# A change to a kernel

A Trainium2 kernel in Tile for eight cores. Each change is traced through the code before it is run; then its result is given, and at the end why.

## The inputs

From the reference program:

~~~python
D_MODEL = 1024
BATCH = 1
SEQ = 256
DEPTH = 1
HEAD_DIM = 64
NSA_KV_GROUPS = 2
NSA_HEADS = (D_MODEL // 2) // HEAD_DIM
NSA_HPG = NSA_HEADS // NSA_KV_GROUPS
NSA_WIDTH = NSA_HEADS * HEAD_DIM
NSA_BRANCHES = 3
CMP_BLOCK = 32
CMP_STRIDE = 16
CMP_HIDDEN = 256
SEL_BLOCK = 64
SEL_TOPN = 16
WINDOW = 512
DIFF_QK_DIM = 64
DIFF_V_DIM = 2 * DIFF_QK_DIM
DIFF_HEADS = (D_MODEL - NSA_WIDTH) // DIFF_V_DIM
DIFF_WIDTH = DIFF_HEADS * DIFF_V_DIM
MIX_WIDTH = NSA_WIDTH + DIFF_WIDTH
N_ATTN_HEADS = NSA_HEADS + DIFF_HEADS
OFF_NSA_KV = NSA_WIDTH
OFF_NSA_GATE = OFF_NSA_KV + NSA_BRANCHES * 2 * NSA_KV_GROUPS * HEAD_DIM
OFF_DIFF_Q = OFF_NSA_GATE + NSA_HEADS * NSA_BRANCHES
OFF_DIFF_K = OFF_DIFF_Q + DIFF_HEADS * 2 * DIFF_QK_DIM
OFF_DIFF_V = OFF_DIFF_K + DIFF_HEADS * 2 * DIFF_QK_DIM
IN_COLS = OFF_DIFF_V + DIFF_WIDTH
REL_BUCKETS = 32
REL_MAX_DIST = 128
PEER_HEADS = 8
PEER_NKEYS = 128
PEER_EXPERTS = PEER_NKEYS ** 2
PEER_TOPK = 16
PEER_QDIM = 256
QBLOCK = 128
def setup_float32(seed: int = 0) -> dict:
    key = jax.random.key(0)
    ks = jax.random.split(key, 22)
    f32 = jnp.float32
    L, D = DEPTH, D_MODEL
    def nrm(k, shape, sd):
        return sd * jax.random.normal(k, shape, f32)
    return {
        'x': nrm(ks[0], (BATCH, SEQ, D), 1.0),
        'c': nrm(ks[1], (BATCH, D), 1.0),
        'rel_bias': nrm(ks[2], (REL_BUCKETS, N_ATTN_HEADS), 0.5),
        'ada_w': nrm(ks[3], (L, D, 6 * D), 0.5 * D ** -0.5),
        'ada_b': nrm(ks[4], (L, 6 * D), 0.02),
        'norm1_g': 1.0 + nrm(ks[5], (L, D), 0.02),
        'norm2_g': 1.0 + nrm(ks[6], (L, D), 0.02),
        'w_in': nrm(ks[7], (L, D, IN_COLS), D ** -0.5),
        'w_out': nrm(ks[8], (L, MIX_WIDTH, D), MIX_WIDTH ** -0.5),
        'cmp_pos': nrm(ks[9], (L, 2, CMP_BLOCK, HEAD_DIM), 0.02),
        'cmp_w1': nrm(ks[10], (L, 2, CMP_BLOCK * HEAD_DIM, CMP_HIDDEN), (CMP_BLOCK * HEAD_DIM) ** -0.5),
        'cmp_w2': nrm(ks[11], (L, 2, CMP_HIDDEN, HEAD_DIM), CMP_HIDDEN ** -0.5),
        'lam_q1': nrm(ks[12], (L, DIFF_QK_DIM), 0.1),
        'lam_k1': nrm(ks[13], (L, DIFF_QK_DIM), 0.1),
        'lam_q2': nrm(ks[14], (L, DIFF_QK_DIM), 0.1),
        'lam_k2': nrm(ks[15], (L, DIFF_QK_DIM), 0.1),
        'diff_subln_g': 1.0 + nrm(ks[16], (L, DIFF_V_DIM), 0.02),
        'peer_wq': nrm(ks[17], (L, D, PEER_HEADS * PEER_QDIM), D ** -0.5),
        'peer_sub_keys': nrm(ks[18], (L, 2, PEER_NKEYS, PEER_QDIM // 2), (PEER_QDIM // 2) ** -0.5),
        'peer_u': nrm(ks[19], (L, PEER_EXPERTS, D), D ** -0.5),
        'peer_v': nrm(ks[20], (L, PEER_EXPERTS, D), 1.0),
        'final_g': 1.0 + nrm(ks[21], (D,), 0.02),
    }
def setup_float32(seed=0):
    import zlib
    import numpy as np
    out = dict(_drawn_inputs(seed))
    spreads = {}
    factors = {'norm1_g': 4.566,
     'cmp_pos': 22.009,
     'lam_q1': 2.972,
     'lam_q2': 21.916,
     'diff_subln_g': 19.554,
     'final_g': 7.544,
     'norm2_g': 3.745}
    for name, (base, spread) in spreads.items():
        noise = np.random.default_rng([zlib.crc32(name.encode()), seed]).standard_normal(out[name].shape)
        drawn = base * np.exp(spread * noise) if base else spread * noise
        out[name] = __import__('jax').numpy.asarray(drawn.astype(out[name].dtype))
    for name, factor in factors.items():
        out[name] = (out[name] * factor).astype(out[name].dtype)
    return out
def setup_inputs():
    return {k: jnp.asarray(v).astype(jnp.bfloat16) for k, v in setup_float32(0).items()}
~~~

## The kernel

This version passes the check below. Parts that the changes do not touch are left out, as marked.

~~~python
import math
import ml_dtypes
import numpy as np
import concourse.bass as bass
from concourse import mybir
A = mybir.AluOpType
F = mybir.ActivationFunctionType
X = mybir.AxisListType.X
BF = mybir.dt.bfloat16
F32 = mybir.dt.float32
I32 = mybir.dt.int32
CORES = ("core_a", "core_b", "hbm")
NEG = -1e30
def input_shard_spec():
    return {
        "c": (None, CORES),
        "ada_w": (None, CORES, None),
        "peer_u": (None, CORES, None),
        "peer_v": (None, CORES, None),
    }
def _consts():
    c = np.zeros((128, 128 * 4 + 2 + 512), np.float32)
# ... lines 23 to 35 left out
def _codes():
    t = [(a << 4) | b for a in range(2) for b in range(16)]
    t += [(a << 4) | b for a in (2, 3) for b in range(5)]
    t += [(a << 4) | b for a in range(4, 16) for b in range(3)]
    row = np.concatenate([np.arange(128), np.arange(128), np.array(t)]).astype(np.int32)
    return np.broadcast_to(row, (128, row.size)).copy()
LAM_INIT = 0.8 - 0.6 * math.exp(-0.3 * 0)
def kernel(tc, ins, outs):
    with tc.manual_schedule():
        _body(tc, ins, outs[0])
def _body(tc, ins, out):
    nc = tc.nc
    V, S, G, T, SY = nc.vector, nc.scalar, nc.gpsimd, nc.tensor, nc.sync
    mm = T.matmul
    cst = nc.inline_tensor(_consts(), name="cst")
    cstu = nc.inline_tensor(_codes(), name="cstu")
    gate = nc.dram_tensor("gate", [16, 1], F32)
    gateb = nc.dram_tensor("gateb", [16, 1], BF)
    dd = nc.dram_tensor("dtoep", [12, 512], BF)
    with tc.sbuf_pool(name="sb", bufs=1) as sb, tc.psum_pool(name="pa", bufs=4) as pa, tc.psum_pool(
        name="pb", bufs=2
    ) as pb, tc.psum_pool(name="pt", bufs=2) as ptp, tc.sbuf_pool(name="unp", bufs=2) as unp:
        def st(shape, dt, name, tag=None):
            return sb.tile(shape, dt, name=name, tag=tag or name)
        def PA(shape=(128, 512), dt=F32):
            return pa.tile(list(shape), dt, name="pa")
        def PB(shape=(128, 512), dt=F32):
            return pb.tile(list(shape), dt, name="pb")
        def PT(shape=(128, 1024), dt=BF):
            return ptp.tile(list(shape), dt, name="pt")
        cs = st([128, 514 + 512], BF, "cs")
        ccol = st([128, 1], BF, "ccol")
        xn = st([128, 2, 1024], BF, "xn", "xn")
# ... lines 69 to 71 left out
        S.dma_start(out=cs[:, 0:514], in_=cst[:, 0:514])
        SY.dma_start(out=ccol[:], in_=ins["c"].rearrange("o p -> p o"))
        xv = ins["x"].rearrange("o (j p) d -> p (o j) d", p=128)
        SY.dma_start(out=xn[:, 0], in_=xv[:, 0])
        SY.dma_start(out=ada1[:], in_=ins["ada_w"][0, :, 0:2048])
        SY.dma_start(out=xn[:, 1], in_=xv[:, 1])
        S.preload_act_table_set("natural_log_exp_and_others")
        S.dma_start(out=relx[0:32, :], in_=ins["rel_bias"][:, :])
        S.dma_start(out=cs[:, 514:1026], in_=cst[:, 514:1026])
        pid = SY.partition_id()
        pidG = G.partition_id()
        pidS = S.partition_id()
        ident, anti, iota, ones, vld, Eoh = (
            cs[:, 0:128], cs[:, 128:256], cs[:, 256:384], cs[:, 384:512], cs[:, 512:513], cs[:, 514:1026],
        )
# ... lines 87 to 92 left out
        W = ins["w_in"].rearrange("o (k p) n -> p (o k) n", p=128)
        wa = st([128, 8, 963], BF, "wa", "wa")
# ... lines 95 to 97 left out
        def load_w(dst, n, src):
            SY.dma_start(out=wa[:, :, dst : dst + n], in_=W[:, :, bass.ds(src, n)])
        w1 = st([128, 16, 64], BF, "w1")
        posr = st([16, 128], BF, "posr")
        ada2 = st([128, 4096], BF, "ada2")
        w2 = st([64, 2, 4, 64], BF, "w2")
        xo = st([32, 1024], BF, "xo")
        woN = st([128, 4, 1024], BF, "woN")
        woD = st([128, 4, 1024], BF, "woD")
        wq = st([128, 8, 256], BF, "wq")
        skr = st([128, 2, 128], BF, "skr")
        codes = st([128, 256 + 78], I32, "codes")
        vv = st([128, 16, 1024], BF, "vv")
        U = ins["peer_u"].rearrange("o (n p) d -> p (o n) d", p=128)
        Vd = ins["peer_v"].rearrange("o (n p) d -> p (o n) d", p=128)
        ngate = iter(range(16))
        def hold(ap):
            i = next(ngate)
            SY.dma_start(out=(gate if ap.dtype == F32 else gateb)[i : i + 1, :], in_=ap)
        mod1 = st([128, 8, 16], F32, "mod1")
        mod2 = st([128, 8, 32], F32, "mod2")
        hidA = st([64, 8, 30], BF, "hidA")
        rN = st([128, 8, 32], BF, "rN")
        rD = st([128, 8, 16], BF, "rD")
        H = st([128, 8, 8, 32], BF, "H")
        RT = [st([128, 3, 16], BF, f"RT{j}") for j in range(2)]
        GR = [st([128, 8, 256], BF, f"GR{j}") for j in range(2)]
        rR = [st([128, 8, 128], BF, f"rR{j}") for j in range(2)]
        fin = [st([128, 8, 128], BF, f"fin{j}") for j in range(2)]
        allb = [mod1, mod2, hidA, rN, rD, H, *RT, *GR, *rR, *fin]
        with tc.collective(replica_groups=[list(range(8))], shared_outs=[b[:] for b in allb], sems=len(allb)) as cc:
            sem = iter(cc.sems)
            def xchg(dst, src, **kw):
                s = next(sem)
                n = cc.remote_dma_broadcast_einops(dst, src, remote_sem=s, **kw)
                cc.wait_inc(s, n, acquire=[dst])
# ... lines 134 to 141 left out
            V.reciprocal(ce[:], ce[:])
            sil = st([128, 2], BF, "sil")
            V.tensor_mul(cf[:], ce[:], cf[:])
            V.tensor_copy(sil[:, 0:1], cf[:])
            V.tensor_sub(sil[:, 1:2], cf[:], sil[:, 0:1])
            ss = st([128, 2], F32, "ss")
            junk = st([128, 128], BF, "junk")
            hT = st([128, 8, 256], BF, "hT")
            rstd1 = st([128, 2], F32, "rstd1")
            XP = [PA() for _ in range(4)]
            def rsqrt(dst, src, tmp, scale):
                S.activation(tmp, src, F.Ln, scale=scale, bias=epst[:, 0:1])
                S.activation(dst, tmp, F.Exp, scale=-0.5)
            def xp(k):
                return XP[k // 2][:, (k % 2) * 256 : (k % 2) * 256 + 256]
            def x_half(j):
                S.activation(hT[:, 4 * j : 4 * j + 4].rearrange("p a b -> p (a b)"), xn[:, j], F.Square, accum_out=ss[:, j : j + 1])
                rsqrt(rstd1[:, j : j + 1], ss[:, j : j + 1], ss[:, j : j + 1], 1.0 / 1024)
                dhi = st([128, 128], BF, f"dhi{j}")
                dlo = st([128, 128], BF, f"dlo{j}")
                V.tensor_scalar_mul(dhi[:], ident, rstd1[:, j : j + 1])
                V.scalar_tensor_tensor(out=dlo[:], in0=ident, scalar=rstd1[:, j : j + 1], in1=dhi[:], op0=A.mult, op1=A.subtract)
                return dhi, dlo
            def x_mm(j, d, ks=range(8)):
                for k in ks:
                    for i in range(2):
                        mm(xp(k)[:, j * 128 : (j + 1) * 128], lhsT=xn[:, j, k * 128 : (k + 1) * 128], rhs=d[i][:], start=(i == 0), stop=(i == 1))
            wt = ptp.tile([128, 512], F32, name="pt")
            def warm(n):
                for _ in range(n):
                    mm(wt[:], lhsT=ident, rhs=cs[:, 0:512], start=True, stop=True)
            warm(5)
            d0 = x_half(0)
            x_mm(0, d0, range(4))
            pm = PB()
            for n in range(16):
                mm(pm[:, 2 * n : 2 * n + 2], lhsT=ada1[:, n * 128 : (n + 1) * 128], rhs=sil[:], start=True, stop=True)
            pd = PB()
            mm(pd[0:12, :], lhsT=relx[:], rhs=Eoh[0:33, :], start=True, stop=True)
            dsb = st([12, 512], BF, "dsb")
            m1s = st([128, 16], F32, "m1s")
            V.reduce_sum(m1s[:], pm[:, 0:32].rearrange("p (j h) -> p j h", h=2), axis=X)
            xchg(mod1[:], m1s[:], repeat="R p f -> S p R f")
            x_mm(0, d0, range(4, 8))
            d1 = x_half(1)
            V.tensor_copy(dsb[:], pd[0:12, :])
            G.dma_start(out=dd[:, :], in_=dsb[:])
            bN = st([128, 256], BF, "bN")
            base = dd[bass.ds(pidG, 1), 0:16]
            G.dma_start(out=bN[:], in_=bass.AP(dd, base.offset, [[1, 128], [1, 256]]))
            bD = st([128, 256], BF, "bD")
            base = dd[bass.ds(pidG // 2 + 8, 1), bass.ds((1 - pidG % 2) * 16, 16)]
            G.dma_start(out=bD[:], in_=bass.AP(dd, base.offset, [[32, 8], [1, 16], [1, 256]]))
            lamq = st([128, 4, 64], BF, "lamq")
            for i, n in enumerate(("lam_q1", "lam_k1", "lam_q2", "lam_k2")):
                G.dma_start(out=lamq[:, i, :], in_=ins[n][0, :].partition_broadcast(128))
            pv = PT()
            T.transpose(pv[:, 0:73], vrow[0:73, :], ident[0:73, 0:73])
            vt = st([128, 73], F32, "vt")
            V.tensor_copy(vt[:], pv[:, 0:73])
# ... lines 202 to 206 left out
            x_mm(1, d1)
            warm(4)
            load_w(0, 128, 512 + par * 128)
            hold(m1s[0:1, 0:1])
            SY.dma_start(out=posr[:], in_=ins["cmp_pos"].rearrange("o v (a b) d -> (o v) a (b d)", b=2)[bass.ds(par, 1)].rearrange("v a f -> (v a) f"))
            load_w(128, 64, 768 + g64)
            load_w(192, 64, 1024 + g64)
            SY.dma_start(
                out=w1[:],
                in_=ins["cmp_w1"].rearrange("o v (a p) h -> p (o v) a h", p=128)[:, bass.ds(par, 1), :, bass.ds((pid // 2) * 64, 64)].rearrange("p v a h -> p (v a) h"),
            )
            load_w(256, 64, pid * 64)
            load_w(579, 128, 1816 + d128)
            load_w(707, 128, 1304 + d128)
            load_w(576, 3, 1280 + pid * 3)
            load_w(320, 64, 896 + g64)
            load_w(384, 64, 1152 + g64)
# ... lines 224 to 240 left out
            def xf_(*ks):
                for k in ks:
                    S.activation(xf[:, k], xp(k), F.Identity, scale=a1[:, k : k + 1], bias=shA[:, k : k + 1])
                    if k % 2 == 0:
                        G.tensor_tensor(out=hL[:, k], in0=xf[:, k], in1=hT[:, k], op=A.subtract)
            def proj(c0, n=128, pool=PA, more=False):
                p = pool()
                for k in range(8):
                    mm(p[0:n, 0:256], lhsT=wa[:, k, c0 : c0 + n], rhs=hT[:, k], start=(k == 0), stop=(k == 7 and not more))
                return p
            def proj_lo(p, c0):
                for k in (0, 2, 4, 6, 1, 3, 5, 7):
                    mm(p[:, 0:256], lhsT=wa[:, k, c0 : c0 + 128], rhs=hL[:, k], start=False, stop=(k == 7))
            tok = st([128, 2, 256], BF, "tok")
            p = proj(0, pool=PB)
            S.copy(tok[0:64, 0, :], p[0:64, 0:256])
            V.tensor_copy(tok[64:128, 0, 0:255], p[0:64, 1:256])
            S.copy(tok[0:64, 1, :], p[64:128, 0:256])
            V.tensor_copy(tok[64:128, 1, 0:255], p[64:128, 1:256])
            p = proj(128, pool=PB)
            kT = st([128, 256], BF, "kT")
            S.copy(kT[:], p[:, 0:256])
            xf_(0, 1, 2, 3, 4, 5, 6, 7)
            pp_ = PT()
            T.transpose(pp_[:, 0:16], posr[:], ident[0:16, 0:16])
            posT = st([128, 16], BF, "posT")
            V.tensor_copy(posT[:], pp_[:, 0:16])
            ph = PB()
            for a in range(16):
                mm(ph[0:64, 0:30], lhsT=w1[:, a], rhs=tok[:, :, 2 * a : 2 * a + 225 : 16], start=(a == 0), stop=(a == 15))
            for a in range(16):
                mm(ph[0:64, 32:33], lhsT=w1[:, a], rhs=posT[:, a : a + 1], start=(a == 0), stop=(a == 15))
            p = proj(256, 64, pool=PB)
            qT = st([128, 256], BF, "qT")
            for k in (1, 3):
# ... lines 276 to 282 left out
            V.tensor_scalar(out=hu[:], in0=hu[:], scalar1=0.044715, scalar2=1.0, op0=A.mult, op1=A.add)
            V.tensor_mul(hu[:], hu[:], hx[:])
            V.tensor_scalar_max(hu[:], hu[:], -50.0)
            S.activation(hu[:], hu[:], F.Exp, scale=-2.0 * math.sqrt(2.0 / math.pi))
            V.tensor_scalar_add(hu[:], hu[:], 1.0)
            V.reciprocal(hu[:], hu[:])
            hid = st([64, 30], BF, "hid")
            V.tensor_mul(hid[:], hu[:], hx[:])
            xchg(hidA[:], hid[:], repeat="R p f -> S p R f")
            S.mul(qT[0:64, :], p[0:64, 0:256], 0.125)
            S.mul(qT[64:128, :], p[0:64, 0:256], 0.125)
            pdk = proj(579, 128, PB, True)
            hold(hu[0:1, 0:1])
            un0 = st([128, 2, 1024], BF, "un0", "xn")
            SY.dma_start(out=un0[:], in_=U[:, 0:2])
            SY.dma_start(out=ada2[:], in_=ins["ada_w"][0, :, 2048:6144])
            SY.dma_start(out=xo[:], in_=ins["x"][0, bass.ds(pid * 32, 32), :])
            SY.dma_start(out=woN[:], in_=ins["w_out"][0, 0:512].rearrange("(h p) n -> p h n", p=128))
            SY.dma_start(out=woD[:], in_=ins["w_out"][0, 512:1024].rearrange("(h p) n -> p h n", p=128))
            def maxes(segs, name):
                nm = st([128, len(segs)], F32, name + "m")
                for i, (ap, w) in enumerate(segs):
                    V.tensor_reduce(out=nm[:, i : i + 1], in_=ap, axis=X, op=A.max, negate=True)
                return nm
            def exps(segs, nm, name):
                sm = st([128, len(segs)], F32, name + "s")
                P = []
                for i, (ap, w) in enumerate(segs):
                    pt = st([128, w], BF, f"{name}p{i}")
                    S.activation(pt[:], ap, F.Exp, bias=nm[:, i : i + 1], accum_out=sm[:, i : i + 1])
                    P.append(pt)
                V.reciprocal(sm[:], sm[:])
                return P, sm
            def diag(scal, name):
                d = st([128, 128], BF, name)
                V.tensor_scalar_mul(d[:], ident, scal)
                return d
            def nsa_logits(j):
                w = 128 * (j + 1)
                L = [PA(), PA()]
                for b in range(2):
                    mm(L[b][:, 0:w], lhsT=anti, rhs=bN[:, 128 - 128 * j : 256], start=True, stop=False)
                    mm(L[b][:, 0:w], lhsT=qT[b * 64 : (b + 1) * 64, j * 128 : (j + 1) * 128], rhs=kT[b * 64 : (b + 1) * 64, 0:w], start=False, stop=True)
                return [(L[b][:, 0:w], w) for b in range(2)]
            def nsa_coef(j, sm):
                c = st([128, 2], F32, f"cf{j}")
                V.tensor_mul(c[:], sm[:], gt[:, j, 1:3])
                return [diag(c[:, i : i + 1], f"dn{j}{i}") for i in range(2)]
            def nsa_pt(j, P, dgn):
                pp = PA()
                for b in range(2):
                    for s in range(j + 1):
                        c = b * (j + 1) + s
                        mm(pp[:, c * 128 : (c + 1) * 128], lhsT=P[b][:, s * 128 : (s + 1) * 128], rhs=dgn[b][:], start=True, stop=True)
                pT_ = st([128, 256 * (j + 1)], BF, f"pT{j}")
                S.copy(pT_[:], pp[:, 0 : 256 * (j + 1)])
                return pT_
            def nsa_o(j, pT_):
                for b in range(2):
                    for s in range(j + 1):
                        c = b * (j + 1) + s
                        mm(pN[:, j * 128 : (j + 1) * 128], lhsT=vn[:, s, b * 128 : (b + 1) * 128], rhs=pT_[:, c * 128 : (c + 1) * 128], start=(c == 0), stop=False)
            uT = st([128, 16, 8, 128], BF, "uT")
            un1 = unp.tile([128, 2, 1024], BF, name="un")
            un = [un0[:], un1[:]]
            def u_t(e):
                pu = PT()
                for k in range(8):
                    T.transpose(pu[:, k * 128 : (k + 1) * 128], un[e // 2][:, e % 2, k * 128 : (k + 1) * 128], ident)
                return pu
            def u_e(e, pu, eng):
                dst = uT[:, e].rearrange("p k t -> p (k t)")
                if eng is V:
                    V.tensor_copy(dst, pu[:])
                else:
                    S.copy(dst, pu[:])
            def u_pair(i, ev=None):
                p0, p1 = u_t(2 * i), u_t(2 * i + 1)
                u_e(2 * i, p0, ev or V)
                u_e(2 * i + 1, p1, S)
# ... lines 363 to 387 left out
            kc = st([64, 15], BF, "kc")
            S.copy(kc[:], pk[0:64, bass.ds((pidS // 4) * 15, 15)])
            vc = st([15, 128], BF, "vc")
            for u in range(2):
                S.copy(vc[:, u * 64 : (u + 1) * 64], pk[0:15, bass.ds((pidS // 4) * 64 + 64, 64)])
            lp = st([128, 2, 64], F32, "lp")
            V.tensor_mul(lp[:], lamq[:, 0::2, :], lamq[:, 1::2, :])
            ls = st([128, 2], F32, "ls")
            V.reduce_sum(ls[:], lp[:], axis=X)
            S.activation(ls[:], ls[:], F.Exp)
            nlam = st([128, 1], F32, "nlam")
            V.tensor_sub(nlam[:], ls[:, 1:2], ls[:, 0:1])
            V.tensor_scalar_add(nlam[:], nlam[:], -LAM_INIT)
            LD = [PA(), PA()]
            for m in range(2):
                mm(LD[m][:, 0:256], lhsT=anti, rhs=bD[:], start=True, stop=False)
            for m in range(2):
                mm(LD[m][:, 0:256], lhsT=dqT[m * 64 : (m + 1) * 64].rearrange("p s i -> p (s i)"), rhs=dkT[m * 64 : (m + 1) * 64, :], start=False, stop=True)
            sd = [(LD[m][:, 0:256], 256) for m in range(2)]
            md_ = maxes(sd, "dif")
# ... lines 408 to 410 left out
            for j in range(2):
                p = PA()
                for k in range(8):
                    mm(p[:, 0:259], lhsT=hT[:, k, j * 128 : (j + 1) * 128], rhs=wa[:, k, 320:579], start=(k == 0), stop=(k == 7))
                pvs.append(p)
            PD, smd = exps(sd, md_, "dif")
            V.tensor_mul(smd[:, 1:2], smd[:, 1:2], nlam[:])
            dg = [diag(smd[:, m : m + 1], f"dg{m}") for m in range(2)]
            Lc = PA()
            for j in range(2):
                nb = 7 + 8 * j
                mm(Lc[:, j * 16 : j * 16 + nb], lhsT=anti, rhs=bN[:, 159 - 128 * j : 256 : 16], start=True, stop=False)
                mm(Lc[:, j * 16 : j * 16 + nb], lhsT=qT[0:64, j * 128 : (j + 1) * 128], rhs=kc[:, 0:nb], start=False, stop=True)
            pq = PA()
            for s in range(2):
                for m in range(2):
                    mm(pq[:, s * 128 : (s + 1) * 128], lhsT=PD[m][:, s * 128 : (s + 1) * 128], rhs=dg[m][:], start=(m == 0), stop=(m == 1))
            for j in range(2):
                p = pvs[j]
                V.tensor_scalar_max(gt[:, j], p[:, 256:259], -80.0)
                S.copy(vn[:, j, 256:384], p[:, 128:256])
            S.activation(gt[:], gt[:], F.Exp, scale=-1.0)
            sc = [(Lc[:, j * 16 : j * 16 + 7 + 8 * j], 7 + 8 * j) for j in range(2)]
            pdT = st([128, 256], BF, "pdT")
            V.tensor_copy(pdT[:], pq[:, 0:256])
            mc = maxes(sc, "cm")
            V.tensor_scalar_add(gt[:], gt[:], 1.0)
            V.reciprocal(gt[:], gt[:])
            V.tensor_mul(gt[:, 0, 0:1], gt[:, 0, 0:1], vld)
            pN = PB()
            dg1 = nsa_coef(1, sm1)
            Pc, smc = exps(sc, mc, "cm")
            po = PA()
            for s in range(2):
                mm(po[:, 0:128], lhsT=pdT[:, s * 128 : (s + 1) * 128], rhs=vn[:, s, 256:384], start=(s == 0), stop=(s == 1))
            so = st([128, 1], F32, "so")
            S.activation(junk[:], po[:, 0:128], F.Square, accum_out=so[:])
            rsqrt(so[:], so[:], so[:], 1.0 / 128)
            od = st([128, 128], BF, "od")
            V.tensor_copy(od[:], po[:, 0:128])
            dg0 = nsa_coef(0, sm0)
            dgo = diag(so[:, 0:1], "dgo")
            for j in (0, 1):
                p = pvs[j]
                V.tensor_copy(
                    vn[:, j, 0:256].rearrange("p (b u d) -> p b u d", b=2, u=2),
                    p[:, 0:128].rearrange("p (b d) -> p b d", b=2).unsqueeze(2).to_broadcast([128, 2, 2, 64]),
                )
            pT1 = nsa_pt(1, P1, dg1)
            pz = PA()
            mm(pz[:, 0:128], lhsT=od[:], rhs=dgo[:], start=True, stop=True)
            sD = st([128, 8, 16], BF, "sD")
            V.tensor_scalar_mul(sD[:], pz[:, 0:128].rearrange("p (s i) -> p s i", s=8), subg[:, 0:1])
            xchg(rD[:], sD[:], rearrange="R p S t -> S p R t")
            pT0 = nsa_pt(0, P0, dg0)
            V.tensor_mul(smc[:], smc[:], gt[:, :, 0])
            dgc = [diag(smc[:, j : j + 1], f"dgc{j}") for j in range(2)]
            nsa_o(1, pT1)
            pc_ = PB()
            for j in range(2):
                nb = 7 + 8 * j
                mm(pc_[0:nb, j * 128 : (j + 1) * 128], lhsT=Pc[j][:, 0:nb], rhs=dgc[j][:], start=True, stop=True)
            pTc = st([15, 256], BF, "pTc")
            V.tensor_copy(pTc[0:7, 0:128], pc_[0:7, 0:128])
            V.tensor_copy(pTc[:, 128:256], pc_[0:15, 128:256])
            mm(pN[:, 128:256], lhsT=vc[:, :], rhs=pTc[:, 128:256], start=False, stop=True)
            nsa_o(0, pT0)
            mm(pN[:, 0:128], lhsT=vc[0:7, :], rhs=pTc[0:7, 0:128], start=False, stop=True)
            sN = st([128, 8, 32], BF, "sN")
            S.copy(sN[:].rearrange("p s t -> p (s t)"), pN[:, 0:256])
            xchg(rN[:], sN[:], rearrange="R p S t -> S p R t")
            pm2 = PB()
            for n in range(32):
                mm(pm2[:, 2 * n : 2 * n + 2], lhsT=ada2[:, n * 128 : (n + 1) * 128], rhs=sil[:], start=True, stop=True)
            m2s = st([128, 32], F32, "m2s")
            V.reduce_sum(m2s[:], pm2[:, 0:64].rearrange("p (j h) -> p j h", h=2), axis=X)
            xchg(mod2[:], m2s[:], repeat="R p f -> S p R f")
            pxo = PT()
            for k in range(8):
                T.transpose(pxo[:, k * 32 : (k + 1) * 32], xo[:, k * 128 : (k + 1) * 128], ident[0:32, 0:32])
            xoT = st([128, 8, 32], F32, "xoT")
            V.tensor_copy(xoT[:].rearrange("p k t -> p (k t)"), pxo[:, 0:256])
            u_pair(0)
            def bk(ap, n=32):
                return ap.unsqueeze(2).to_broadcast([128, 8, n])
            def bt(ap, n=32):
                return ap.unsqueeze(1).to_broadcast([128, 8, n])
            unw = st([128, 4, 2, 1024], BF, "unw", "wa")
            un += [unw[:, i] for i in range(4)]
            for i in range(1, 4):
                SY.dma_start(out=un[i], in_=U[:, 2 * i : 2 * i + 2])
            hold(rN[0:1, 0, 0:1])
            SY.dma_start(out=wq[:], in_=ins["peer_wq"].rearrange("o (k p) n -> p (o k) n", p=128)[:, :, bass.ds(pid * 256, 256)])
            SY.dma_start(out=skr[:], in_=ins["peer_sub_keys"].rearrange("o v k d -> k (o v) d"))
            SY.dma_start(out=codes[:], in_=cstu[:, :])
            for i in range(4, 6):
                SY.dma_start(out=un[i], in_=U[:, 2 * i : 2 * i + 2])
            iotaR = st([128, 128, 16], BF, "iotaR", "hT")
            G.tensor_copy(iotaR[:], iota.unsqueeze(2).to_broadcast([128, 128, 16]))
            psk = PT()
            skT = st([128, 2, 128], BF, "skT")
            for p_ in range(2):
                T.transpose(psk[:, p_ * 128 : (p_ + 1) * 128], skr[:, p_], ident)
            V.tensor_copy(skT[:].rearrange("p a b -> p (a b)"), psk[:, 0:256])
            un6 = unp.tile([128, 2, 1024], BF, name="un")
            un7 = st([128, 2, 1024], BF, "un7", "xn")
            un += [un6[:], un7[:]]
            for i in range(6, 8):
                SY.dma_start(out=un[i], in_=U[:, 2 * i : 2 * i + 2])
            rN2 = st([128, 4, 32], BF, "rN2")
            V.tensor_copy(rN2[0:64], rN[0:64, 0::2, :])
            V.tensor_copy(rN2[64:128], rN[64:128, 1::2, :])
            md = st([128, 32], F32, "md")
            V.reduce_sum(md[:], mod2[:].rearrange("p r f -> p f r"), axis=X)
            V.tensor_add(md[:], md[:], bT[:, 16:48])
            gA, shF, gF = md[:, 0:8], md[:, 8:16], md[:, 24:32]
            a2 = st([128, 8], F32, "a2")
            V.tensor_scalar_add(a2[:], md[:, 16:24], 1.0)
            V.tensor_mul(a2[:], a2[:], vt[:, 56:64])
            pw = PB()
            for c in range(8):
                d = pw[:, c * 32 : (c + 1) * 32]
                for h in range(4):
                    mm(d, lhsT=woN[:, h, c * 128 : (c + 1) * 128], rhs=rN2[:, h], start=(h == 0), stop=False)
                for h in range(4):
                    mm(d, lhsT=woD[:, h, c * 128 : (c + 1) * 128], rhs=rD[:, 2 * h : 2 * h + 2].rearrange("p a b -> p (a b)"), start=False, stop=(h == 3))
            u_e(2, u_t(2), S)
            x1 = st([128, 8, 32], F32, "x1")
            V.tensor_mul(x1[:], pw[:, 0:256].rearrange("p (k t) -> p k t", k=8), bk(gA))
            V.tensor_add(x1[:], x1[:], xoT[:])
            def colnorm(xx, name, n):
                sq = st([128, 8, n], BF, name + "q")
                V.tensor_mul(sq[:], xx, xx)
                pn = PB()
                for k in range(8):
                    mm(pn[:, 0:n], lhsT=ones, rhs=sq[:, k], start=(k == 0), stop=(k == 7))
                r = st([128, n], F32, name + "r")
                rsqrt(r[:], pn[:, 0:n], r[:], 1.0 / 1024)
                return r
            r2 = colnorm(x1[:], "n2", 32)
            h2 = st([128, 8, 32], F32, "h2")
            V.tensor_mul(h2[:], x1[:], bk(a2[:]))
            pu3 = u_t(3)
            V.tensor_mul(h2[:], h2[:], bt(r2[:]))
            hs = st([128, 8, 32], BF, "hs")
            V.tensor_add(hs[:], h2[:], bk(shF))
            xchg(H[:], hs[:], repeat="R p k t -> S p R k t")
            u_e(3, pu3, V)
            u_pair(2)
            u_pair(3)
            hold(H[0:1, 7, 7, 31:32])
            for i in range(4):
                SY.dma_start(out=vv[:, 2 * i : 2 * i + 2], in_=Vd[:, 2 * i : 2 * i + 2])
            qp = st([128, 2, 2, 8, 16], BF, "qp")
            for p_ in range(2):
                pq_ = PB()
                for k in range(8):
                    mm(pq_[:, 0:256], lhsT=wq[:, k, p_ * 128 : (p_ + 1) * 128], rhs=H[:, :, k, :], start=(k == 0), stop=(k == 7))
                V.tensor_copy(qp[:, p_].rearrange("p j r i -> p r j i"), pq_[:, 0:256].rearrange("p (r j i) -> p r j i", r=8, j=2))
            act = st([128, 16, 256], BF, "act", "ada2")
            def umm(e2):
                p = PA()
                for i in range(2):
                    for k in range(8):
                        mm(p[:, i * 256 : (i + 1) * 256], lhsT=uT[:, 2 * e2 + i, k], rhs=H[:, :, k, :], start=(k == 0), stop=(k == 7))
                return p
            def gelu(e2, p):
                S.activation(act[:, 2 * e2 : 2 * e2 + 2].rearrange("p a t -> p (a t)"), p[:], F.Gelu_apprx_tanh)
            def uphase(e2):
                gelu(e2, umm(e2))
            iota16 = iota[:, 0:16]
            psb = []
            for j in range(2):
                p = PB()
                for p_ in range(2):
                    mm(p[:, p_ * 128 : (p_ + 1) * 128], lhsT=qp[:, p_, j].rearrange("p r i -> p (r i)"), rhs=skT[:, p_], start=True, stop=True)
                psb.append(p)
            zs = []
            rts_ = []
            def topk(j):
                v16 = st([128, 2, 16], F32, f"v16{j}")
                w_ = st([128, 2, 128], F32, f"w_{j}", ("ada1", "w1")[j])
                w2_ = st([128, 2, 128], F32, f"w2_{j}", ("w2", "xo")[j])
                yield
                V.scalar_tensor_tensor(out=w_[:].rearrange("p a b -> p (a b)").bitcast(I32), in0=psb[j][:, 0:256].bitcast(I32), scalar=-128, in1=codes[:, 0:256], op0=A.bitwise_and, op1=A.bitwise_or)
                for p_ in range(2):
                    yield
                    V.max(out=v16[:, p_, 0:8], in_=w_[:, p_])
                for p_ in range(2):
                    yield
                    V.match_replace(out=w2_[:, p_], in_to_replace=v16[:, p_, 0:8], in_values=w_[:, p_], imm_value=-3e38)
                for p_ in range(2):
                    yield
                    V.max(out=v16[:, p_, 8:16], in_=w2_[:, p_])
                cand = st([128, 78], F32, f"cand{j}")
                for o, a0, na, nb in ((0, 0, 2, 16), (32, 2, 2, 5), (42, 4, 12, 3)):
# ... lines 607 to 613 left out
                yield
                V.scalar_tensor_tensor(out=cand[:].bitcast(I32), in0=cand[:].bitcast(I32), scalar=-256, in1=codes[:, 256:334], op0=A.bitwise_and, op1=A.bitwise_or)
                cw = st([128, 78], F32, f"cw{j}")
                best = st([128, 16], F32, f"best{j}")
# ... lines 618 to 639 left out
                rt = st([128, 3, 16], BF, f"rt{j}")
                zs.append(z)
                oh = st([128, 2, 16, 16], BF, f"oh{j}")
                yield
# ... lines 644 to 647 left out
                with nc.allow_low_precision("small exact integers"):
                    V.reduce_sum(rt[:, 0:2], oh[:], axis=X)
                yield
                V.reciprocal(z[:], z[:])
                yield
                V.tensor_scalar_mul(rt[:, 2], be[:], z[:, 0:1])
                rts_.append(rt)
            def run(*gens):
                live = list(gens)
                while live:
                    for g in list(live):
                        try:
                            next(g)
                        except StopIteration:
                            live.remove(g)
            def steps(g, n):
                for _ in range(n):
                    next(g)
            def send_rt(j, rt):
                prt = PT()
                for q in range(3):
                    T.transpose(prt[0:16, q * 128 : (q + 1) * 128], rt[:, q], ident)
                rts = st([16, 3, 8, 16], BF, f"rts{j}")
                V.tensor_copy(rts[:].rearrange("k q s i -> k (q s i)"), prt[0:16, 0:384])
                xchg(RT[j][:], rts[:], rearrange="R k q S i -> S (R k) q i")
            late = st([128, 2, 2, 2048], BF, "late", "wa")
            wv = late[:, 0].rearrange("p j (e r i) -> p j e r i", e=16, r=8)
            o1 = late[:, 1, 0].rearrange("p (c t) -> p c t", t=16)
            o2 = late[:, 1, 1].rearrange("p (c t) -> p c t", t=16)
            GS = [st([128, 8, 16, 16], BF, f"GS{j}", ("woN", "hL")[j]) for j in range(2)]
            def onehots(j):
                def b(q):
                    return RT[j][:, q, :].unsqueeze(1).to_broadcast([128, 128, 16])
                V.tensor_tensor(out=o2, in0=iotaR[:], in1=b(1), op=A.is_equal)
                V.tensor_tensor(out=o1, in0=iotaR[:], in1=b(0), op=A.is_equal)
                V.tensor_tensor(out=o1, in0=o1, in1=b(2), op=A.mult)
            def gates_mm(j, g0=0, g1=4):
                for i4 in range(g0, g1):
                    pg = PB()
                    for i in range(4):
                        t = i4 * 4 + i
                        mm(pg[:, i * 128 : (i + 1) * 128], lhsT=o2[:, :, t], rhs=o1[:, :, t], start=True, stop=True)
                    S.copy(GS[j][:].rearrange("p s e t -> p t (s e)")[:, i4 * 4 : i4 * 4 + 4, :], pg[:].rearrange("p (t c) -> p t c", t=4))
                if g1 == 4:
                    xchg(GR[j][:], GS[j][:].rearrange("p s e t -> p s (e t)"), rearrange="R p S f -> S p R f")
            def load_v(lo, hi, ap):
                hold(ap)
                for i in range(lo, hi):
                    SY.dma_start(out=vv[:, 2 * i : 2 * i + 2], in_=Vd[:, 2 * i : 2 * i + 2])
            t0, t1 = topk(0), topk(1)
            p0, p1 = umm(0), umm(1)
            n = 8
            steps(t0, 8)
            while not rts_:
                next(t0, None)
                next(t1, None)
                n += 1
                if n == 17:
                    u_pair(4, S)
            p2 = umm(2)
            send_rt(0, rts_[0])
            run(t1)
            p3 = umm(3)
            S.preload_act_table_set("gelu_apprx_tanh_and_others")
            gelu(0, p0)
            gelu(1, p1)
            send_rt(1, rts_[1])
            gelu(2, p2)
            gelu(3, p3)
            u_pair(5, S)
            load_v(4, 6, RT[1][0:1, 0, 0:1])
            uphase(4)
            onehots(0)
            u_pair(6, S)
            gates_mm(0, 0, 2)
            u_pair(7, S)
            gates_mm(0, 2, 4)
            uphase(5)
            load_v(6, 8, GR[0][0:1, 0, 0:1])
            onehots(1)
            uphase(6)
            gates_mm(1, 0, 2)
            uphase(7)
            gates_mm(1, 2, 4)
            acv = act[:].rearrange("p e (r j i) -> p e r j i", r=8, j=2)
            sR = [st([128, 8, 8, 16], BF, f"sR{j}", ("woN", "woD")[j]) for j in range(2)]
            def weigh(j):
                gr = GR[j][:].rearrange("p r (e i) -> p e r i", e=16)
                for e in range(0, 16, 4):
                    V.tensor_mul(wv[:, j, e : e + 4], acv[:, e : e + 4, :, j, :], gr[:, e : e + 4])
            def vphase(j, mid=()):
# ... lines 739 to 745 left out
                for h in range(2):
# ... lines 747 to 749 left out
                    )
                xchg(rR[j][:], sR[j][:].rearrange("p s d t -> p s (d t)"), rearrange="R p S f -> S p R f")
            def final(j):
                pf = PB()
                for r in range(8):
                    mm(pf[:, 0:128], lhsT=ident, rhs=rR[j][:, r], start=(r == 0), stop=(r == 7))
                y = st([128, 8, 16], F32, f"y{j}")
                V.tensor_mul(y[:], pf[:, 0:128].rearrange("p (k t) -> p k t", k=8), bk(gF, 16))
# ... lines 758 to 763 left out
                yield
                py = PT()
                T.transpose(py[:, 0:128], yb[:].rearrange("p i k -> p (i k)"), ident)
                fs = st([128, 128], BF, f"fs{j}")
                V.tensor_copy(fs[:], py[:, 0:128])
                xchg(fin[j][:], fs[:], repeat="R p f -> S p R f")
                ov = out.rearrange("o (r j i) (k c) -> (o j) (i k) r c", r=8, j=2, k=8)
                for h in range(2):
                    (SY, S)[h].dma_start(out=ov[j][:, 4 * h : 4 * h + 4], in_=fin[j][:, 4 * h : 4 * h + 4])
            weigh(0)
            S.preload_act_table_set("natural_log_exp_and_others")
# ... lines 775 to 780 left out
~~~

## The check

Each version is built for the chip and then run in the instruction-level simulator with its race detector on. The run must end, and the outputs must be finite and agree with the reference within bounds. A version can fail by a data race, a semaphore race, a deadlock, NaN or inf, wrong values, a read of memory that it has not written, or a refusal by the build. The simulator fills memory that was never written with NaN and refuses most reads of bytes that still belong to an earlier tile. Tile gives a tile its slot at its first write; tiles of one tag take their slots in the order in which the code first writes them, while other ready work may be reordered; a deadlock over slots is found when the kernel is built. The race detector takes semaphore waits and drains, with what follows from them, as order. Queue order serves between TensorE's matmuls and transposes, except in the row-tile case below; on another engine it does not order a compute instruction's write after an earlier compute instruction's read, whatever the distance. It also counts as data races, when nothing orders them, two engines on one PSUM bank and 32-partition quadrant, reads included; two matmuls from different row tiles of one tiling mode into one bank and quadrant; and two Pool instructions in which different Q7 cores both read or both write the same 16 partitions, the cores being counted from each operand's start partition. A wait on an engine's compute instruction covers its earlier compute instructions. Most reads of SBUF or PSUM bytes last written under another tensor's name are refused, padding included.

## Change 1, to the kernel above

~~~diff
--- before.py
+++ after.py
@@ -166,10 +166,10 @@
                 for k in ks:
                     for i in range(2):
                         mm(xp(k)[:, j * 128 : (j + 1) * 128], lhsT=xn[:, j, k * 128 : (k + 1) * 128], rhs=d[i][:], start=(i == 0), stop=(i == 1))
-            wt = ptp.tile([128, 512], F32, name="pt")
-            def warm(n):
+            def warm(n, w=512):
+                wt = PT((128, 512), F32)
                 for _ in range(n):
-                    mm(wt[:], lhsT=ident, rhs=cs[:, 0:512], start=True, stop=True)
+                    mm(wt[:, 0:w], lhsT=ident, rhs=cs[:, 0:w], start=True, stop=True)
             warm(5)
             d0 = x_half(0)
             x_mm(0, d0, range(4))
@@ -292,6 +292,7 @@
             S.mul(qT[0:64, :], p[0:64, 0:256], 0.125)
             S.mul(qT[64:128, :], p[0:64, 0:256], 0.125)
             pdk = proj(579, 128, PB, True)
+            SY.dma_start(out=skr[:], in_=ins["peer_sub_keys"].rearrange("o v k d -> k (o v) d"))
             hold(hu[0:1, 0:1])
             un0 = st([128, 2, 1024], BF, "un0", "xn")
             SY.dma_start(out=un0[:], in_=U[:, 0:2])
@@ -431,6 +432,7 @@
                 S.copy(vn[:, j, 256:384], p[:, 128:256])
             S.activation(gt[:], gt[:], F.Exp, scale=-1.0)
             sc = [(Lc[:, j * 16 : j * 16 + 7 + 8 * j], 7 + 8 * j) for j in range(2)]
+            warm(2, 256)
             pdT = st([128, 256], BF, "pdT")
             V.tensor_copy(pdT[:], pq[:, 0:256])
             mc = maxes(sc, "cm")
@@ -443,6 +445,9 @@
             po = PA()
             for s in range(2):
                 mm(po[:, 0:128], lhsT=pdT[:, s * 128 : (s + 1) * 128], rhs=vn[:, s, 256:384], start=(s == 0), stop=(s == 1))
+            pm2 = PB()
+            for n in range(32):
+                mm(pm2[:, 2 * n : 2 * n + 2], lhsT=ada2[:, n * 128 : (n + 1) * 128], rhs=sil[:], start=True, stop=True)
             so = st([128, 1], F32, "so")
             S.activation(junk[:], po[:, 0:128], F.Square, accum_out=so[:])
             rsqrt(so[:], so[:], so[:], 1.0 / 128)
@@ -450,6 +455,7 @@
             V.tensor_copy(od[:], po[:, 0:128])
             dg0 = nsa_coef(0, sm0)
             dgo = diag(so[:, 0:1], "dgo")
+            warm(1, 256)
             for j in (0, 1):
                 p = pvs[j]
                 V.tensor_copy(
@@ -457,12 +463,22 @@
                     p[:, 0:128].rearrange("p (b d) -> p b d", b=2).unsqueeze(2).to_broadcast([128, 2, 2, 64]),
                 )
             pT1 = nsa_pt(1, P1, dg1)
+            m2s = st([128, 32], F32, "m2s")
+            V.reduce_sum(m2s[:], pm2[:, 0:64].rearrange("p (j h) -> p j h", h=2), axis=X)
+            xchg(mod2[:], m2s[:], repeat="R p f -> S p R f")
             pz = PA()
             mm(pz[:, 0:128], lhsT=od[:], rhs=dgo[:], start=True, stop=True)
             sD = st([128, 8, 16], BF, "sD")
             V.tensor_scalar_mul(sD[:], pz[:, 0:128].rearrange("p (s i) -> p s i", s=8), subg[:, 0:1])
             xchg(rD[:], sD[:], rearrange="R p S t -> S p R t")
             pT0 = nsa_pt(0, P0, dg0)
+            psk = PT()
+            skT = st([128, 2, 128], BF, "skT")
+            for p_ in range(2):
+                T.transpose(psk[:, p_ * 128 : (p_ + 1) * 128], skr[:, p_], ident)
+            pxo = PT()
+            for k in range(8):
+                T.transpose(pxo[:, k * 32 : (k + 1) * 32], xo[:, k * 128 : (k + 1) * 128], ident[0:32, 0:32])
             V.tensor_mul(smc[:], smc[:], gt[:, :, 0])
             dgc = [diag(smc[:, j : j + 1], f"dgc{j}") for j in range(2)]
             nsa_o(1, pT1)
@@ -470,53 +486,40 @@
             for j in range(2):
                 nb = 7 + 8 * j
                 mm(pc_[0:nb, j * 128 : (j + 1) * 128], lhsT=Pc[j][:, 0:nb], rhs=dgc[j][:], start=True, stop=True)
+            warm(3, 256)
             pTc = st([15, 256], BF, "pTc")
             V.tensor_copy(pTc[0:7, 0:128], pc_[0:7, 0:128])
             V.tensor_copy(pTc[:, 128:256], pc_[0:15, 128:256])
             mm(pN[:, 128:256], lhsT=vc[:, :], rhs=pTc[:, 128:256], start=False, stop=True)
             nsa_o(0, pT0)
             mm(pN[:, 0:128], lhsT=vc[0:7, :], rhs=pTc[0:7, 0:128], start=False, stop=True)
+            warm(4)
             sN = st([128, 8, 32], BF, "sN")
             S.copy(sN[:].rearrange("p s t -> p (s t)"), pN[:, 0:256])
-            xchg(rN[:], sN[:], rearrange="R p S t -> S p R t")
-            pm2 = PB()
-            for n in range(32):
-                mm(pm2[:, 2 * n : 2 * n + 2], lhsT=ada2[:, n * 128 : (n + 1) * 128], rhs=sil[:], start=True, stop=True)
-            m2s = st([128, 32], F32, "m2s")
-            V.reduce_sum(m2s[:], pm2[:, 0:64].rearrange("p (j h) -> p j h", h=2), axis=X)
-            xchg(mod2[:], m2s[:], repeat="R p f -> S p R f")
-            pxo = PT()
-            for k in range(8):
-                T.transpose(pxo[:, k * 32 : (k + 1) * 32], xo[:, k * 128 : (k + 1) * 128], ident[0:32, 0:32])
             xoT = st([128, 8, 32], F32, "xoT")
             V.tensor_copy(xoT[:].rearrange("p k t -> p (k t)"), pxo[:, 0:256])
+            V.tensor_copy(skT[:].rearrange("p a b -> p (a b)"), psk[:, 0:256])
+            xchg(rN[:], sN[:], rearrange="R p S t -> S p R t")
+            unw = st([128, 4, 2, 1024], BF, "unw", "wa")
+            un += [unw[:, i] for i in range(4)]
+            un6 = unp.tile([128, 2, 1024], BF, name="un")
+            for i in range(1, 3):
+                SY.dma_start(out=un[i], in_=U[:, 2 * i : 2 * i + 2])
+            hold(sN[0:1, 0, 0:1])
+            SY.dma_start(out=wq[:], in_=ins["peer_wq"].rearrange("o (k p) n -> p (o k) n", p=128)[:, :, bass.ds(pid * 256, 256)])
+            un += [un6[:]]
+            for i in range(3, 7):
+                SY.dma_start(out=un[i], in_=U[:, 2 * i : 2 * i + 2])
+            SY.dma_start(out=codes[:], in_=cstu[:, :])
             u_pair(0)
+            pu2 = u_t(2)
+            u_e(2, pu2, S)
             def bk(ap, n=32):
                 return ap.unsqueeze(2).to_broadcast([128, 8, n])
             def bt(ap, n=32):
                 return ap.unsqueeze(1).to_broadcast([128, 8, n])
-            unw = st([128, 4, 2, 1024], BF, "unw", "wa")
-            un += [unw[:, i] for i in range(4)]
-            for i in range(1, 4):
-                SY.dma_start(out=un[i], in_=U[:, 2 * i : 2 * i + 2])
-            hold(rN[0:1, 0, 0:1])
-            SY.dma_start(out=wq[:], in_=ins["peer_wq"].rearrange("o (k p) n -> p (o k) n", p=128)[:, :, bass.ds(pid * 256, 256)])
-            SY.dma_start(out=skr[:], in_=ins["peer_sub_keys"].rearrange("o v k d -> k (o v) d"))
-            SY.dma_start(out=codes[:], in_=cstu[:, :])
-            for i in range(4, 6):
-                SY.dma_start(out=un[i], in_=U[:, 2 * i : 2 * i + 2])
             iotaR = st([128, 128, 16], BF, "iotaR", "hT")
             G.tensor_copy(iotaR[:], iota.unsqueeze(2).to_broadcast([128, 128, 16]))
-            psk = PT()
-            skT = st([128, 2, 128], BF, "skT")
-            for p_ in range(2):
-                T.transpose(psk[:, p_ * 128 : (p_ + 1) * 128], skr[:, p_], ident)
-            V.tensor_copy(skT[:].rearrange("p a b -> p (a b)"), psk[:, 0:256])
-            un6 = unp.tile([128, 2, 1024], BF, name="un")
-            un7 = st([128, 2, 1024], BF, "un7", "xn")
-            un += [un6[:], un7[:]]
-            for i in range(6, 8):
-                SY.dma_start(out=un[i], in_=U[:, 2 * i : 2 * i + 2])
             rN2 = st([128, 4, 32], BF, "rN2")
             V.tensor_copy(rN2[0:64], rN[0:64, 0::2, :])
             V.tensor_copy(rN2[64:128], rN[64:128, 1::2, :])
@@ -534,7 +537,6 @@
                     mm(d, lhsT=woN[:, h, c * 128 : (c + 1) * 128], rhs=rN2[:, h], start=(h == 0), stop=False)
                 for h in range(4):
                     mm(d, lhsT=woD[:, h, c * 128 : (c + 1) * 128], rhs=rD[:, 2 * h : 2 * h + 2].rearrange("p a b -> p (a b)"), start=False, stop=(h == 3))
-            u_e(2, u_t(2), S)
             x1 = st([128, 8, 32], F32, "x1")
             V.tensor_mul(x1[:], pw[:, 0:256].rearrange("p (k t) -> p k t", k=8), bk(gA))
             V.tensor_add(x1[:], x1[:], xoT[:])
@@ -557,8 +559,10 @@
             xchg(H[:], hs[:], repeat="R p k t -> S p R k t")
             u_e(3, pu3, V)
             u_pair(2)
-            u_pair(3)
-            hold(H[0:1, 7, 7, 31:32])
+            hold(hs[0:1, 0, 0:1])
+            un7 = st([128, 2, 1024], BF, "un7", "xn")
+            un += [un7[:]]
+            SY.dma_start(out=un[7], in_=U[:, 14:16])
             for i in range(4):
                 SY.dma_start(out=vv[:, 2 * i : 2 * i + 2], in_=Vd[:, 2 * i : 2 * i + 2])
             qp = st([128, 2, 2, 8, 16], BF, "qp")
@@ -663,11 +667,13 @@
             def steps(g, n):
                 for _ in range(n):
                     next(g)
+            rtss = []
             def send_rt(j, rt):
                 prt = PT()
                 for q in range(3):
                     T.transpose(prt[0:16, q * 128 : (q + 1) * 128], rt[:, q], ident)
                 rts = st([16, 3, 8, 16], BF, f"rts{j}")
+                rtss.append(rts)
                 V.tensor_copy(rts[:].rearrange("k q s i -> k (q s i)"), prt[0:16, 0:384])
                 xchg(RT[j][:], rts[:], rearrange="R k q S i -> S (R k) q i")
             late = st([128, 2, 2, 2048], BF, "late", "wa")
@@ -702,6 +708,8 @@
                 next(t0, None)
                 next(t1, None)
                 n += 1
+                if n == 12:
+                    u_pair(3, S)
                 if n == 17:
                     u_pair(4, S)
             p2 = umm(2)
@@ -715,7 +723,7 @@
             gelu(2, p2)
             gelu(3, p3)
             u_pair(5, S)
-            load_v(4, 6, RT[1][0:1, 0, 0:1])
+            load_v(4, 6, rtss[1][0:1, 0, 0, 0:1])
             uphase(4)
             onehots(0)
             u_pair(6, S)
@@ -723,7 +731,7 @@
             u_pair(7, S)
             gates_mm(0, 2, 4)
             uphase(5)
-            load_v(6, 8, GR[0][0:1, 0, 0:1])
+            load_v(6, 8, GS[0][0:1, 7, 15, 15:16])
             onehots(1)
             uphase(6)
             gates_mm(1, 0, 2)
~~~

### Trace

1. The hunks, in order.
   - `warm`: takes a width, and each call now makes its own tile `wt = PT((128, 512), F32)` (tag `pt`, 2 banks).
   - `skr` DMA: moved up on SY, ahead of `hold(hu…)`.
   - `warm(2, 256)` and `warm(1, 256)`: added in the attention part.
   - `pm2` (tag `pb`, 2 banks): moved up to just after `po`.
   - `m2s` and its `xchg`: moved ahead of `pz`.
   - `psk` and `pxo` transposes (tag `pt`): moved after `nsa_pt(0…)`.
   - `warm(3, 256)` and `warm(4)`: added; the `xoT` and `skT` copies now follow them.
   - SY loads: reordered around `hold(sN…)`; `un6` is made earlier, `un7` later.
   - `u_t(2)`: moved after `u_pair(0)`.
   - `u_pair(3)`: moved into the topk loop at `n == 12`.
   - Holds: now read `sN`, `hs`, `rtss[1]` and `GS[0]`.

2. `wt` as a fresh tile. A [128, 512] F32 tile is 2048 bytes per partition, one bank, as is [128, 1024] BF. Nobody reads `wt`, so its slot frees once its matmuls are done. The operands `ident` and `cs[:, 0:w]` were loaded by the first `cs` DMA (columns 0:514). With w = 256 the output stays inside the bank, with start and stop set. Unwritten columns are never read. Whether an omitted line names `wt` cannot be seen.

3. `pm2` in pool `pb`. Could three tiles want two banks at once? First writes now run `pm2` (after `po`), `pN` (in `nsa_o(1, pT1)`), `pc_`. `pN = PB()` is called earlier, but the slot comes at first write.
   - `pm2` takes a bank left by an earlier `pb` tile; the readers of `pdk` and whatever else holds a bank lie partly in omitted lines, all earlier in the code.
   - `pN` takes the other bank.
   - `pc_` needs `pm2` released. Its reader `V.reduce_sum(m2s[:], pm2[:, 0:64]…)` stands before `pz`, hence before `pc_`, and needs only PE work already issued.
   - Next, `pw` gets a bank from `pc_` (read by the two `pTc` copies) or `pN` (read by `sN`).

   No cycle.

4. Does `pm2` block PE on data? It reads `ada2`, loaded on SY behind `hold(hu…)` and `un0`. `un0` has tag `xn` and waits for the `x_mm` reads of `xn`, long done. Nothing on SY up to `ada2` needs PE work after `pm2`, so the stall is finite.

5. Accumulation bits in `pN`. The Trainium skill's page on PSUM says a matmul with first_mm clears the bits over the whole bank and written quadrants. `nsa_o(1)` opens columns 128:256, `vc` closes them, and only then does `nsa_o(0)` open 0:128. That order is kept; `pm2`, `pc_` and the warm matmuls are in other banks.

6. Pool `pt` around `warm(3, 256)`. `psk` takes one bank and `pxo` the other. Then `warm(3)` first-writes a third tile, while the readers `V.tensor_copy(xoT…, pxo…)` and `V.tensor_copy(skT…, psk…)` stand later in the code. Is there a cycle? PE stops at `warm(3)` until V frees a bank.
   - V before those copies holds `smc`, the two `dgc` diags, and two `pTc` copies.
   - The `pTc` copies read `pc_`, whose matmuls precede `warm(3)` on PE. `smc` needs `gt` and `Pc`'s sums, both earlier.
   - `xoT` needs the eight `pxo` transposes, and `skT` the two `psk` ones; both precede `warm(3)`.
   - `sN` is on S and is not in V's path.

   V therefore reaches both copies with PE stopped. One bank frees for `warm(3)`, the other for `warm(4)`, whichever tile gets which. The remaining condition is that the scheduler lets V's ready copies go ahead of a blocked PE write. The stated rule that other ready work may be reordered allows that; a strictly program-order emission would not. This is the weakest place.

7. After that, `u_pair(0)` needs two `pt` banks and `wt` tiles have no readers, so these free in PE order. `pu2` is evacuated at once on S, `pu3` by V's `u_e(3, pu3, V)`. Nothing else is held.

8. PSUM conflicts. V reads `pxo` and `psk` in their own banks while `warm(3)` waits for a release, so no two engines share a bank. `pxo` transposes use K = 32 from partition 0 and warm uses K = 128 from partition 0, so no second row tile of one mode appears.

9. List `un`. It starts with `un0`, `un1`; four `unw` make indices 2..5. `un6` is appended before `range(3, 7)`, so index 6 exists. `un7` becomes index 7, loaded with `U[:, 14:16]`, right for e = 14, 15. `unp` has two buffers, for `un1` and `un6`. `un7` (tag `xn`) waits for `u_pair(0)`'s reads of `un0`, earlier on PE. `unw` (tag `wa`) waits for the projections, also earlier. `late` reuses `wa`: its first write is in `onehots(0)`, after `u_pair(5)`, the last reader of `unw`.

10. `u_pair(3, S)` at `n == 12`. n starts at 8 and rises by one per trip; the old code relies on reaching 17 for `u_pair(4)`, so 12 is passed. It writes `uT[:, 6:8]`, first read by `umm(3)` after the loop. `umm(0)` and `umm(1)` read e = 0..3, `umm(2)` reads 4, 5, all written earlier.

11. Holds. Each source is BF, one element, so it goes to `gateb`; the printed count of calls is unchanged. `rtss[1][0:1, 0, 0, 0:1]` is written by V in `send_rt(1)` just above. `GS[0][0:1, 7, 15, 15:16]` is written by the last S copy (i4 = 3, t = 15) in `gates_mm(0, 2, 4)`. `sR[0]` reuses tag `woN`, but its slot must wait for that DMA read. The dropped reads of `rN`, `H`, `RT[1]` and `GR[0]` only delayed loads into `wq`, `vv` and others that no peer writes. The real consumers on V and PE still follow `cc.wait_inc(… acquire=[dst])`.

12. Exchange order becomes `mod2`, `rD`, `rN`. Each call takes its own semaphore by `next(sem)` and all eight cores run the same text, so numbering matches. `m2s` needs no remote data that comes later, so no core waits on a peer in a circle.

13. Moved reads of plain data. `skr` has its own tag and is loaded well before `psk`. `xo` is loaded before `pxo`; `w2_1` reuses its slot in topk. `act` reuses `ada2` after `pm2`. No tile grows, so space is unchanged.

14. Weighing: no certain fault was found. The riskiest new access is the first write of `wt` in `warm(3, 256)` with `psk` and `pxo` both live; the lines that close it are `V.tensor_copy(xoT…)` and `V.tensor_copy(skT…)`, which need no PE work behind that write. A build deadlock there is the main residual possibility. The forecast is a pass.

Verdict before the run: it passes the check (chance of passing: 75 in 100).

### Result

The version passed the check.

## Why change 1 passed

A near version deadlocked:

~~~text
concourse.bass_interp.DeadlockException: Deadlock detected!
Tile pt_685 (needed by I-686, InstMatmult from kernel.py::481) is waiting for a slot of tag 'pt' (without tag= or offset=, a tile's tag is its name) of pool 'pt' (bufs=2); all of that tag's slots are held by pt_187, pt_681.
If the tiles on a line above must be live at the same time, raise bufs= for their tag or give some of them another tag.
Core 0, ins I-687, InstMatmult from kernel.py::481 deadlocked waiting for instruction I-686, InstMatmult from kernel.py::481 to start in instruction I-687
[cut]
~~~

From that version to this one:

~~~diff
--- before.py
+++ after.py
@@ -167,6 +167,6 @@
                     for i in range(2):
                         mm(xp(k)[:, j * 128 : (j + 1) * 128], lhsT=xn[:, j, k * 128 : (k + 1) * 128], rhs=d[i][:], start=(i == 0), stop=(i == 1))
-            wt = PT((128, 512), F32)
             def warm(n, w=512):
+                wt = PT((128, 512), F32)
                 for _ in range(n):
                     mm(wt[:, 0:w], lhsT=ident, rhs=cs[:, 0:w], start=True, stop=True)
@@ -501,11 +501,4 @@
             V.tensor_copy(skT[:].rearrange("p a b -> p (a b)"), psk[:, 0:256])
             xchg(rN[:], sN[:], rearrange="R p S t -> S p R t")
-            u_pair(0)
-            pu2 = u_t(2)
-            u_e(2, pu2, S)
-            def bk(ap, n=32):
-                return ap.unsqueeze(2).to_broadcast([128, 8, n])
-            def bt(ap, n=32):
-                return ap.unsqueeze(1).to_broadcast([128, 8, n])
             unw = st([128, 4, 2, 1024], BF, "unw", "wa")
             un += [unw[:, i] for i in range(4)]
@@ -519,4 +512,11 @@
                 SY.dma_start(out=un[i], in_=U[:, 2 * i : 2 * i + 2])
             SY.dma_start(out=codes[:], in_=cstu[:, :])
+            u_pair(0)
+            pu2 = u_t(2)
+            u_e(2, pu2, S)
+            def bk(ap, n=32):
+                return ap.unsqueeze(2).to_broadcast([128, 8, n])
+            def bt(ap, n=32):
+                return ap.unsqueeze(1).to_broadcast([128, 8, n])
             iotaR = st([128, 128, 16], BF, "iotaR", "hT")
             G.tensor_copy(iotaR[:], iota.unsqueeze(2).to_broadcast([128, 128, 16]))
~~~

The place most exposed was pool `pt`, with two slots and several short `warm` bursts added among the transposes. What keeps it right is `wt = PT((128, 512), F32)` inside `warm`: each burst makes its own tile, whose matmuls nobody reads, so its slot frees once they are done.

In the near version the same line stood before `def warm`, one tile for every call. Its last access was then the last `warm` burst in the code, `warm(4)`, so it held a slot from `warm(5)` until then. The message fits: the slots are held by `pt_187` and `pt_681`, and `pt_685`, needed by a matmul, waits. Counted from the hunk headers, line 481 is `T.transpose(pxo[…`, a transpose that runs as a matmul, so `pt_685` is `pxo`. `pt_681` is then `psk`, first written just before it, and `pt_187`, made far earlier, is `wt`. Both `psk` and `pxo` are first written before `warm(3, 256)` and the last `warm(4)`. PE stands at `pxo`, ahead of the bursts that would end `wt`; `psk`'s reader `V.tensor_copy(skT…` stands after the `xoT` copy, which needs `pxo`.

The deciding rule, two slots all held by live tiles, comes from the message and the code. The move of `u_pair(0)` is not tested by it: line 481 comes before it on PE. That move puts `u_t(2)`, which reads `un[1]`, behind the only printed load of `un[1]`; in the near version it stood ahead of that load. The build found the deadlock, so the near version was not run.

On a chip. No chip run of this version is shown, and a pass in the simulator leaves that open.

The trace in hindsight. The forecast was right. Step 6 decided it: with PE stopped at `warm(3, 256)`, both slots are freed by V copies that need only earlier PE work, and step 2 gave the other half, "its slot frees once its matmuls are done". The pass settles step 6's open doubt, but its "program-order emission would not" is false: V and PE are separate queues, and V's copies wait on nothing behind the blocked write, so program order per engine suffices. Step 11 is right about the dropped holds: `cc.wait_inc` itself holds no engine, but this core's later reads and writes of the `acquire=` buffer wait for the count, with or without a hold on SY. Step 3 rested partly on left-out lines (the earlier `pb` tiles). Step 10's reach to 17 is borne out by the pass of the first version, in which `umm(4)` reads the parts of `uT` that only `u_pair(4, S)` at `n == 17` is seen to write.

To carry over. When bursts that share one scratch tile are added among other tiles of a two-slot tag, check whether the tile is made per burst or once, since one made once holds its slot until its last burst.
